# A change to a kernel

A Trainium2 kernel in raw Bass. Each change is traced through the code before it is run; then its result is given, and at the end why.

## The inputs

From the reference program:

~~~python
D_MODEL = 1024
BATCH = 1
SEQ = 512
DEPTH = 1
MEM_LEN = 256
NSA_HEADS = 8
NSA_HEAD_DIM = 64
NSA_KV_GROUPS = 2
NSA_HEADS_PER_GROUP = NSA_HEADS // NSA_KV_GROUPS
NSA_WIDTH = NSA_HEADS * NSA_HEAD_DIM
KV_WIDTH = NSA_KV_GROUPS * NSA_HEAD_DIM
NSA_GATE_WIDTH = NSA_HEADS * 3
CMP_BLOCK = 32
CMP_STRIDE = 16
CMP_HIDDEN = 256
SLC_BLOCK = 64
SLC_TOPN = 16
WINDOW = 512
Q_BLOCK = 128
FORCE_BONUS = 1e4
GMLP_WIDTH = 512
GMLP_GROUPS = 4
GMLP_GROUP_DIM = GMLP_WIDTH // GMLP_GROUPS
GMLP_CHUNK = 128
N_BRANCHES = 2
IN_SPLITS = (NSA_WIDTH, KV_WIDTH, KV_WIDTH, KV_WIDTH, KV_WIDTH, KV_WIDTH, KV_WIDTH,
             NSA_GATE_WIDTH, GMLP_WIDTH, GMLP_WIDTH, N_BRANCHES * D_MODEL)
IN_PROJ_WIDTH = NSA_WIDTH + 6 * KV_WIDTH + NSA_GATE_WIDTH + 2 * GMLP_WIDTH + N_BRANCHES * D_MODEL
XATTN_HEADS = 4
XATTN_HEAD_DIM = D_MODEL // XATTN_HEADS
PEER_HEADS = 8
PEER_KEYS = 128
PEER_EXPERTS = PEER_KEYS * PEER_KEYS
PEER_QUERY_DIM = 256
PEER_HALF = PEER_QUERY_DIM // 2
~~~

The reference program's inputs, by name, type and shape:

~~~text
x: float32 [1, 512, 1024]
mem: float32 [1, 256, 1024]
g_mix: float32 [1024]
w_in: float32 [1024, 4376]
cmp_pe_k: float32 [32, 64]
cmp_w1_k: float32 [2048, 256]
cmp_b1_k: float32 [256]
cmp_w2_k: float32 [256, 64]
cmp_pe_v: float32 [32, 64]
cmp_w1_v: float32 [2048, 256]
cmp_b1_v: float32 [256]
cmp_w2_v: float32 [256, 64]
gmlp_ln_g: float32 [512]
gmlp_ln_b: float32 [512]
gmlp_ws: float32 [4, 128, 128]
gmlp_bs: float32 [4, 128]
w_nsa_out: float32 [512, 1024]
w_gmlp_out: float32 [512, 1024]
w_mix_out: float32 [1024, 1024]
g_xattn: float32 [1024]
g_mem: float32 [1024]
w_xq: float32 [1024, 1024]
w_xkv: float32 [1024, 2048]
w_xo: float32 [1024, 1024]
g_peer: float32 [1024]
w_peer_q: float32 [1024, 2048]
peer_sub_keys: float32 [8, 2, 128, 128]
peer_u: float32 [16384, 1024]
peer_v: float32 [16384, 1024]
g_final: float32 [1024]
~~~

## The kernel

This version passes the check below. Parts that the changes do not touch are left out, as marked.

~~~python
import numpy as np
from contextlib import ExitStack
import concourse.bass as bass
from concourse import mybir
F32 = mybir.dt.float32
U32 = mybir.dt.uint32
ALU = mybir.AluOpType
ACT = mybir.ActivationFunctionType
AX = mybir.AxisListType
P = 128
S = 512
D = 1024
NT = S // P
KD = D // P
MEM = 256
NM = MEM // P
HEADS, DK, GROUPS = 8, 64, 2
BLOCK, STRIDE = 32, 16
NCMP = S // STRIDE - BLOCK // STRIDE + 1
HID = 256
GW = 512
XH, XD = 4, 256
PH, TOPK, KEYS = 8, 16, 128
EPS = 1e-6
NEG = -1e30
TINY = 1e-30
DK_SCALE = DK ** -0.5
XD_SCALE = XD ** -0.5
CHUNKS = [(0, 1), (1, NT - 1)]
N1 = NT - 1
PICKS0 = PH
GE = 4
NG = TOPK // GE
UG, VG = 4, 2
GE0 = 2
NG0 = TOPK // GE0
UG0, VG0 = 3, 2
ALL0 = PH * NG0
BESIDE_FROM, BESIDE_GROUPS = 2, 62
PROJECT_AT, SCORES_AT, TOPK_AT = 1, 3, 4
NSLOT = 4
def chunk_panels(ch):
    out = []
    for c in range(KD):
        if c % 4 == 0:
            out += [((ch, "nsa_out", c // 4), 0), ((ch, "gmlp_out", c // 4), 1)]
        out.append(((ch, "merge", c), 2 + c % 2))
    rest = [(ch, "mix", j) for j in range(4)] + [(ch, "xq", j) for j in range(4)] + [(ch, "xo", j) for j in range(4)]
    return out + [(p, i % NSLOT) for i, p in enumerate(rest)]
PRE = ([("q", j) for j in range(2)] + [("kvc", j) for j in range(2)] + [("kT",), ("vsw",)] +
       [("v", j) for j in range(2)] + [("w1k", j) for j in range(2)] + [("w1v", j) for j in range(2)] +
       [("u", j) for j in range(2)] + [("xkv", j) for j in range(8)])
PANELS = [(p, (i + 2) % NSLOT) for i, p in enumerate(PRE)] + chunk_panels(0) + chunk_panels(1)
def source_panel(name):
    if not isinstance(name[0], int):
        return PRE.index(name)
    _, key, j = name
    first = {"nsa_out": 0, "gmlp_out": 2, "merge": 4, "mix": 12, "xq": 16, "xo": 20}[key]
    return len(PRE) + first + j
def last_result(panel):
    if isinstance(panel[0], int):
        ch, key, j = panel
        n = CHUNKS[ch][1]
        return {"nsa_out": ("m1", ch, 4 * j + 3), "gmlp_out": ("m1", ch, 4 * j + 3), "merge": ("m1", ch, j),
                "mix": ("mix", ch, j // 2, n - 1), "xq": ("xqt", ch, 2 * j + 1), "xo": ("xo", ch, j // 2, n - 1)}[key]
    key, j = panel[0], panel[1] if len(panel) > 1 else 0
    return {"q": ("q", 2 * j + 1), "kvc": ("kvc", 2 * j + 1), "kT": ("kw",), "vsw": ("vsw", NT - 1),
            "v": ("v", NT - 1), "w1k": ("hid", 0), "w1v": ("hid", 1), "u": ("u", 2 * j + 1),
            "xkv": ("xk", 2 * j + 1) if j < 4 else ("xv", (j - 4) // 2, NM - 1)}[key]
def slot_turns():
    seen, last, out = [0] * NSLOT, [None] * NSLOT, {}
    for name, s in PANELS:
        out[name] = (s, seen[s], last[s])
        seen[s] += 1
        last[s] = name
    return out
NORMS = ([("mix", t) for t in range(NT)] + [("mem", t) for t in range(NM)] +
         [(k, t) for t0, n in CHUNKS for k in "xp" for t in range(t0, t0 + n)])
def items(ch):
    n = CHUNKS[ch][1]
    out = [("y", c) for c in range(KD)]
    out += [it for i in range(n) for it in (("mix", 0, i), ("mix", 1, i), ("nx", i))] + [("nx", n)]
    out += [("xq", c) for c in range(KD)] + [("xa", e) for e in range(XH * n + 3)]
    return out + [it for i in range(n) for it in (("xo", 0, i), ("xo", 1, i), ("np", i))] + [("np", n)]
def item_results(ch, item):
    k, i = item[0], item[1]
    t0, n = CHUNKS[ch]
    if k == "y":
        return [(r, ch, i) for r in ("a", "b", "m0", "m1")]
    if k in ("mix", "xo"):
        return [(k, ch, i, item[2])]
    if k in ("nx", "np"):
        if i == 0:
            return []
        m = NORMS.index((k[1], t0 + i - 1))
        return [("turn", m, 0), ("turn", m, 1)]
    if k == "xq":
        return [("xqt", ch, i)]
    out = [("xs", ch, i)] if i < XH * n else []
    if i >= 3 and (i - 3) % n == n - 1:
        out += [("xot", ch, (i - 3) // n, 0), ("xot", ch, (i - 3) // n, 1)]
    if 2 <= i < XH * n + 2:
        out.append(("xpt", ch, i - 2))
    return out
def interleaved():
    cost = {"y": 11, "mix": 7, "nx": 3, "xq": 5, "xa": 3, "xo": 7, "np": 5, "q1": 5, "s1": 4, "t1": 12}
    seq = items(1) + [("q1", 0), ("q1", 1), ("s1", 0), ("s1", 1)] + [("t1", i) for i in range(N1)]
    total, done, out = sum(cost[i[0]] for i in seq), 0, [[] for _ in range(ALL0)]
    for it in seq:
        out[BESIDE_FROM + done * (BESIDE_GROUPS - BESIDE_FROM) // total].append(it)
        done += cost[it[0]]
    return out
def psum_turns():
    names = []
    for m in range(NT):
        names += [("turn", m, 0), ("turn", m, 1)]
    names += [("q", c) for c in range(4)] + [("kvc", c) for c in range(4)] + [("ks",), ("kw",)]
    names += [("vsw", t) for t in range(NT)] + [("gates",)] + [("v", t) for t in range(NT)]
    names += [("hid", 0), ("hid", 1)] + [("u", c) for c in range(4)]
    names += [n for m in range(NT, NT + NM) for n in (("turn", m, 0), ("turn", m, 1))]
    names += [n for it in FIRST for n in step_results(it)]
    out, last, used = {}, [None] * 8, [0] * 8
    beside = [n for it in items(1) for n in item_results(1, it)]
    for group, banks in ((names, 8), (beside, 6)):
        for i, n in enumerate(group):
            b = i % banks
            out[n] = (b, used[b], last[b])
            used[b] += 1
            last[b] = n
        if banks == 8:
            last_before = list(last)
    return out, last_before, last
def units():
    return [(t, br, h) for t in range(NT) for br in (1, 2) for h in range(HEADS)]
PT_LAG, O_LAG = 2, 4
def step_results(it):
    k, i = it[0], it[1]
    if k == "item":
        return item_results(0, it[1:])
    if k == "cmp":
        return [("kcmp",), ("vcmp",)]
    if k == "c":
        out = [("cs", i, 0), ("cs", i, 1)] if i < NT else []
        out += [("co", i - 2)] if i >= 2 else []
        return out + ([("cpt", i - 1, 0), ("cpt", i - 1, 1)] if 1 <= i <= NT else [])
    if k == "att":
        nu = len(units())
        return ([("s", i)] if i < nu else []) + ([("o", i - O_LAG)] if i >= O_LAG else []) + \
               ([("pt", i - PT_LAG)] if PT_LAG <= i < nu + PT_LAG else [])
    return [it]
def spread(a, b, cost):
    def price(it):
        return cost[it[1] if it[0] == "item" else it[0]]
    out, total_a, total_b = [], sum(map(price, a)), sum(map(price, b))
    a, b, done_a, done_b = list(a), list(b), 0, 0
    while a or b:
        if not b or (a and done_a * total_b <= done_b * total_a):
            done_a += price(a[0])
            out.append(a.pop(0))
        else:
            done_b += price(b[0])
            out.append(b.pop(0))
    return out
def first_part():
    cost = {"spatial": 1, "c": 1, "xk": 1, "xv": 2, "att": 2, "ot": 2, "y": 2, "mix": 2, "nx": 5, "xq": 1, "xa": 2,
            "xo": 2, "np": 5}
    n0 = len(units()) // NT + O_LAG
    out = [("cmp", 0)]
    out += spread([("spatial", t) for t in range(NT)] + [("c", i) for i in range(NT + 2)],
                  [("xk", c) for c in range(KD)], cost)
    out += spread([("att", i) for i in range(n0)], [("xv", j, t) for j in range(2) for t in range(NM)], cost)
    out += spread([("att", i) for i in range(n0, len(units()) + O_LAG)],
                  [("ot", 0)] + [("item",) + it for it in items(0)], cost)
    return out + [("ot", t) for t in range(1, NT)]
FIRST = first_part()
def at_least(eng, sem, value):
    if not isinstance(value, int) or value > 0:
        eng.wait_ge(sem, value)
def stand(eng, sem, value):
    at_least(eng, sem, value)
    if not isinstance(value, int):
        eng.nop(nofuse=True)
class Chain:
    def __init__(self, eng, sem):
        self.eng, self.sem, self.base, self.n = eng, sem, 0, 0
    def step(self, ins):
        ins.then_inc(self.sem, 1)
        self.n += 1
    def join(self, but=0):
        stand(self.eng, self.sem, self.base + self.n - but)
    def link(self, ins):
        self.step(ins)
        self.join()
def hybrid_block(nc, x, mem, gains, w_panels, w_gates, cmp_pe, cmp_b1, cmp_w2, ln_gb, ws_t, bs, peer_w,
                 peer_u, peer_v, out):
    ctx = ExitStack()
    with ctx:
        BASE = 16640
        def at(name, shape, kb, dt=F32):
            return nc.alloc_sbuf_tensor_at(name, shape, dt, offset=BASE + int(kb * 1024))
        ctx.enter_context(nc.sbuf_tensor("arena", [P, 52992], F32))
        h = at("h", [P, NT, D], 0)
        hnT = at("hnT", [P, KD, S], 16)
        hnX = [at("hnX0", [P, KD, P], 172), at("hnX1", [P, KD, N1 * P], 16)]
        W = [at(f"W{s}", [P, 2048], 40 + 8 * s) for s in range(NSLOT)]
        small_at = [32.0]
        def small(name, shape, dt=F32):
            n = (int(np.prod(shape[1:])) * 4 + 31) // 32 * 32
            v = at(name, shape, small_at[0], dt)
            small_at[0] += n / 1024
            assert small_at[0] <= 40
            return v
        ident = small("ident", [P, P])
        wg = small("wg", [P, KD, 24])
        gates = small("gates", [P, NT, 24])
        pe_sb = small("pe_sb", [P, 2, BLOCK // 2])
        b1_sb = small("b1_sb", [P, 2, 2])
        w2_sb = small("w2_sb", [P, 2, 2, DK])
        hid_kb = small_at[0]
        hidT = small("hidT", [P, 2, 2, GROUPS * NCMP])
        kcT = small("kcT", [P, NCMP])
        vc = small("vc", [NCMP, GROUPS, DK])
        cmask = small("cmask", [P, NT, NCMP])
        ckeep = small("ckeep", [P, NT, NCMP])
        ssq = small("ssq", [P, 20])
        rms = small("rms", [P, 20])
        rinv = small("rinv", [P, 20])
        vsum = small("vsum", [P, 4, NT])
        cst = small("cst", [P, 4, HEADS])
        rmax = small("rmax", [P, 64])
        nmax = small("nmax", [P, 64])
        rsum = small("rsum", [P, 64])
        coef = small("coef", [P, 64])
        xst = small("xst", [P, 4, XH * NT])
        eps_col = small("eps_col", [P, 1])
        iota16 = small("iota16", [P, TOPK])
        qT = at("qT", [P, 4, S], 72)
        ksT = at("ksT", [P, S], 80)
        kwT = at("kwT", [P, S], 82)
        vsw = at("vsw", [P, NT, 2, P], 84)
        blk = at("blk", [P, 2, BLOCK // 2, GROUPS, NCMP], 88)
        vn = at("vn", [P, NT, GW], 96)
        oT = at("oT", [P, 4, S], 104)
        uT = at("uT", [P, 4, S], 112)
        sm = at("sm", [P, 3, S], 120)
        pr = at("pr", [P, 4, S], 126)
        pt = at("pt", [P, 3, S], 178)
        yT = [at("yT0", [P, KD, P], 160), at("yT1", [P, KD, N1 * P], 124)]
        otok = at("otok", [P, NT, GW], 136)
        causal = at("causal", [P, 7 * P], 184)
        ln_sb = at("ln_sb", [P, 2, GW], 203)
        wsT = at("wsT", [P, 4, P], 134)
        bs_sb = at("bs_sb", [P, 4, P], 188)
        gv = at("gv", [P, GW], 176)
        xn = at("xn", [P, 2, D], 96)
        sg = [at("sg0", [P, 2, P], 164), at("sg1", [P, 2, N1 * P], 180)]
        gb = [at(f"gain{n}", [P, D], kb) for n, kb in enumerate((168, 172, 199, 203, 199))]
        xkT = at("xkT", [P, KD, MEM], 88)
        xv = at("xv", [P, NM, D], 144)
        xqT = [at("xqT0", [P, KD, P], 152), at("xqT1", [P, KD, N1 * P], 104)]
        xoT = [at("xoT0", [P, KD, P], 160), at("xoT1", [P, KD, N1 * P], 124)]
        mnT = at("mnT", [P, KD, MEM], 152)
        mtok = at("mtok", [P, NM, D], 160)
        xpT = [at("xpT0", [P, NM, P], 165), at("xpT1", [P, NM, N1 * P], 176)]
        xp = at("xp", [P, 2, MEM], 100)
        xpn = at("xpn", [P, 2, MEM], 102)
        hp0 = at("hp0", [P, D], 168)
        hp1 = at("hp1", [P, N1, D], 104)
        pw = at("pw", [P, KD + 1, 2 * KEYS], 190)
        eidx = at("eidx", [P, N1 + 2, TOPK], hid_kb, U32)
        row_no = at("row_no", [P, N1 + 2, TOPK], hid_kb + 0.3125, U32)
        gate = at("gate", [P, N1 + 2, TOPK], hid_kb + 0.625)
        sc_rest = at("sc_rest", [P, 2, KEYS], 185)
        cand = at("cand", [P, TOPK, TOPK], 186)
        cand_rest = at("cand_rest", [P, TOPK * TOPK], 187)
        hot = at("hot", [P, 2, TOPK, TOPK], 187)
        hv = at("hv", [P, 2, TOPK], 189)
        hi = at("hi", [P, 2, TOPK], 189.125, U32)
        hif = at("hif", [P, 2, TOPK], 189.25)
        ij = at("ij", [P, 2, TOPK], 189.375, U32)
        ijf = at("ijf", [P, 2, TOPK], 189.5)
        sel = at("sel", [P, 2, TOPK], 189.625)
        best = at("best", [P, TOPK], 189.75)
        pos = at("pos", [P, TOPK], 189.8125, U32)
        ex = at("ex", [P, TOPK], 189.875)
        pst = at("pst", [P, 4], 189.9375)
        dot = at("dot", [P, TOPK], hid_kb - 1)
        gel = at("gel", [P, TOPK], hid_kb - 1 + 0.0625)
        wgt = at("wgt", [P, TOPK], hid_kb - 1 + 0.125)
        U0 = [at(f"U0_{g}", [P, GE0, D], kb) for g, kb in enumerate((72, 80, 136))]
        V0 = at("V0", [P, VG0, GE0, D], 152)
        pq0 = at("pq0", [P, 2, P], 179)
        U1 = at("U1", [P, UG * GE, D], 40)
        V1 = [at(f"V1_{g}", [P, GE, D], kb) for g, kb in enumerate((136, 120))]
        pq1 = at("pq1", [P, 2, N1 * P], 176)
        scs = at("scs", [P, N1, 2, KEYS], 180)
        diag1 = at("diag1", [P, 2, GE, P], 152)
        bank = ctx.enter_context(nc.psum_tensor("bank", [P, 8, 512], F32))
        PROJ0, SCORES0 = 6, 7
        PROJ1, SCORES1, OUT1 = 0, 1, 2
        def sem(name):
            return ctx.enter_context(nc.semaphore(name))
        panel_loaded = [sem(f"panel_loaded{s}") for s in range(NSLOT)]
        bank_filled = [sem(f"bank_filled{b}") for b in range(8)]
        x_loaded = [sem(f"x_loaded{t}") for t in range(NT)]
        gain_loaded = [sem(f"gain_loaded{n}") for n in range(5)]
        mem_loaded, small_loaded, consts_ready = sem("mem_loaded"), sem("small_loaded"), sem("consts_ready")
        rms_ready, normed, turned_act, turned_dve = sem("rms_ready"), sem("normed"), sem("turned_act"), sem("turned_dve")
        spatial_read, cs_read, co_read, s_read, a_read, b_read = (sem("spatial_read"), sem("cs_read"), sem("co_read"),
                                                                  sem("s_read"), sem("a_read"), sem("b_read"))
        q_ready, blk_ready, kt_ready, vsw_ready = sem("q_ready"), sem("blk_ready"), sem("kt_ready"), sem("vsw_ready")
        gates_ready, v_gelu, v_centred, v_std = sem("gates_ready"), sem("v_gelu"), sem("v_centred"), sem("v_std")
# ... lines 313 to 337 left out
        UNITS = units()
        BESIDE = interleaved()
        def panel(name, k, n):
            return W[slot_of[name][0]][:, :].rearrange("p (k n) -> p k n", k=k, n=n)
        def has_panel(eng, name):
            s, n, _ = slot_of[name]
            eng.wait_ge(panel_loaded[s], 16 * (n + 1))
        def need(eng, name):
            b, n, _ = bank_of[name]
            eng.wait_ge(bank_filled[b], n + 1)
            return bank[:, b, :]
        def nth(ch, j, i):
            return 2 * CHUNKS[0][1] * ch + 2 * i + j + 1
        def unit_no(ch, e):
            return XH * CHUNKS[0][1] * ch + e + 1
        def read_signal(name):
            key, i = name[0], name[1] if len(name) > 1 else 0
            j = name[2] if len(name) > 2 else 0
            if key in ("mix", "xo"):
                return {"mix": h1_ready, "xo": h2_ready}[key], nth(*name[1:])
            if key in ("a", "b", "m0", "m1", "xqt"):
                n = KD * i + j + 1
# ... lines 360 to 372 left out
        def free(ins, name):
            ins.then_inc(read_signal(name)[0], 1)
        def was_read(eng, name):
            eng.wait_ge(*read_signal(name))
        def norm_dst(m):
            kind, t = NORMS[m]
            if kind == "p":
                return hp0[:, :] if t == 0 else hp1[:, t - 1, :]
            return mtok[:, t, :] if kind == "mem" else xn[:, m % 2, :]
        def xn_free(eng, m):
            if NORMS[m][0] in ("mix", "x"):
                before = [b for b in range(m) if b % 2 == m % 2 and NORMS[b][0] in ("mix", "x")]
                if before:
                    need(eng, ("turn", before[-1], 1))
        def turned_dst(m, half):
            kind, t = NORMS[m]
            ks = slice(4 * half, 4 * half + 4)
            if kind == "mix":
                return hnT[:, ks, t * P:(t + 1) * P]
            if kind == "mem":
                return mnT[:, ks, t * P:(t + 1) * P]
            return hnX[0][:, ks, :] if t == 0 else hnX[1][:, ks, (t - 1) * P:t * P]
        def norm_no(kind, t):
            return NORMS.index((kind, t))
        def cols_of(ch):
            t0, n = CHUNKS[ch]
            return slice(t0 * P, (t0 + n) * P)
        def pick_no(hd, i):
            return PICKS0 + hd * N1 + i
        block = ctx.enter_context(nc.Block())
        @block.sync
        def _(sp):
            def gain(n):
                sp.dma_start(gb[n][:], gains[n, :].partition_broadcast(P)).then_inc(gain_loaded[n], 16)
# ... lines 407 to 429 left out
            gain(4)
            with sp.Fori(1, PH) as hd:
                sp.wait_ge(scores1_done, 2 * hd)
                sp.dma_start(pw[:], peer_w[bass.ds(hd, 1)].rearrange("o p k n -> (o p) k n")).then_inc(pw_loaded, 16)
# ... lines 434 to 438 left out
        def _(pool):
# ... lines 440 to 457 left out
            def gather(dst, table, slot, e, signal):
                pool.indirect_dma_start(dst, None, table, bass.IndirectOffsetOnAxis(
                    ap=row_no[:, slot, e:e + 1], axis=0)).then_inc(signal, 16)
            def take_picks(q, slot):
                stand(pool, picks_ready, q + 1)
                pool.tensor_copy(row_no[:, slot, :], eidx[:, slot, :]).then_inc(picks_taken, 1)
                stand(pool, picks_taken, q + 1)
            for G in range(ALL0 + 1):
                if G < ALL0 and G % NG0 == 0:
                    hd = G // NG0
                    at_least(pool, row0_added, (hd - 1) * TOPK)
                    take_picks(hd, N1 + hd % 2)
                for j in range(GE0):
                    if G < ALL0:
                        hd, k = divmod(G, NG0)
                        at_least(pool, dots0_done, GE0 * (G - UG0) + j + 1)
                        gather(U0[G % UG0][:, j, :], peer_u, N1 + hd % 2, k * GE0 + j, u0_loaded[G % UG0])
                    if G:
                        hd, k = divmod(G - 1, NG0)
                        at_least(pool, row0_added, GE0 * (G - 1 - VG0) + j + 1)
                        gather(V0[:, (G - 1) % VG0, j, :], peer_v, N1 + hd % 2, k * GE0 + j, v0_loaded[(G - 1) % VG0])
# ... lines 479 to 482 left out
                def rows_u(k):
                    stand(pool, dots1_done, b * NG + k - NG + 1)
                    for j in range(GE):
                        gather(U1[:, k * GE + j, :], peer_u, i, k * GE + j, u1_loaded[k])
                def rows_v(k):
                    stand(pool, v1_used, b * NG + k - VG + 1)
                    for j in range(GE):
                        gather(V1[k % VG][:, j, :], peer_v, i, k * GE + j, v1_loaded[k % VG])
# ... lines 491 to 501 left out
            for i in range(N1):
                batch(0, i)
            with pool.Fori(1, PH) as hd:
                for i in range(N1):
                    batch(hd, i)
        @block.tensor
        def _(pe):
            order = list(bank_of)
            def begin(name):
                assert order.pop(0) == name, name
                b, _, before = bank_of[name]
                if before:
                    was_read(pe, before)
                return bank[:, b, :]
            def filled(mm, name):
                mm.then_inc(bank_filled[bank_of[name][0]], 1)
            def all_turned(tiles):
                pe.wait_ge(turned_act, tiles)
                pe.wait_ge(turned_dve, tiles)
            def turn(m):
                pe.wait_ge(normed, m + 1)
                src = norm_dst(m)
                for half in range(2):
                    dst = begin(("turn", m, half))
                    for k in range(4):
                        kk = 4 * half + k
                        mm = pe.transpose(dst[:, k * P:(k + 1) * P], src[:, kk * P:(kk + 1) * P], ident[:])
                    filled(mm, ("turn", m, half))
            def product(name, w, act, k_tiles, width=512):
                dst = begin(name)[:, 0:width]
                for k in range(k_tiles):
                    mm = pe.matmul(dst, w(k), act(k), start=(k == 0), stop=(k == k_tiles - 1))
                filled(mm, name)
            def rows(name, act, first, j):
                dst = begin(name)
                for n in range(2):
                    pan = first[:-1] + (2 * j + n,)
                    has_panel(pe, pan)
                    w = panel(pan, KD, 256)
                    for k in range(KD):
                        mm = pe.matmul(dst[:, n * 256:(n + 1) * 256], act(k), w[:, k, :],
                                       start=(k == 0), stop=(k == KD - 1))
                filled(mm, name)
            def cols(key, first, c, act, width=512):
                pan = first[:-1] + (c // 2,)
                has_panel(pe, pan)
                w = panel(pan, KD, 256)
                product(key, lambda k: w[:, k, c % 2 * P:(c % 2 + 1) * P], act, KD, width)
            def hn(k):
                return hnT[:, k, :]
# ... lines 552 to 606 left out
            def spatial(t):
                pe.wait_ge(consts_ready, 7)
                pe.wait_ge(vn_ready, t + 1)
                dst = begin(("spatial", t))
                for g in range(4):
                    mm = pe.matmul(dst[:, g * P:(g + 1) * P], vn[:, t, g * P:(g + 1) * P], wsT[:, g, :],
                                   start=True, stop=True)
                filled(mm, ("spatial", t))
            def q_of(hd, t):
                g = hd // 4
                return qT[g * DK:(g + 1) * DK, hd % 4, t * P:(t + 1) * P]
# ... lines 618 to 673 left out
            def turn_output(t):
                pe.wait_ge(o_added, 16 * (t + 1))
                dst = begin(("ot", t))
                for k in range(4):
                    mm = pe.transpose(dst[:, k * P:(k + 1) * P], otok[:, t, k * P:(k + 1) * P], ident[:])
                filled(mm, ("ot", t))
            def item(ch, it):
# ... lines 681 to 683 left out
                if key == "y":
# ... lines 685 to 695 left out
                    for g in range(2):
                        product((f"m{g}", ch, i), lambda k: w[:, k, g * P:(g + 1) * P], lambda k: hnT[:, k, tok],
                                KD, n * P)
                elif key == "mix":
                    t = it[2]
                    pe.wait_ge(y_ready, KD * (ch + 1))
                    rows(("mix", ch, i, t), lambda k: yT[ch][:, k, t * P:(t + 1) * P], (ch, "mix", 0), i)
                elif key in ("nx", "np"):
                    if i:
                        turn(norm_no(key[1], t0 + i - 1))
                elif key == "xq":
                    all_turned(norm_no("x", t0 + n - 1) + 1)
                    cols(("xqt", ch, i), (ch, "xq", 0), i, lambda k: hnX[ch][:, k, :], n * P)
                elif key == "xa":
                    if i < XH * n:
                        hd, t = divmod(i, n)
# ... lines 712 to 725 left out
                    if 2 <= i < XH * n + 2:
# ... lines 727 to 730 left out
                        filled(mm, ("xpt", ch, i - 2))
                elif key == "xo":
                    t = it[2]
                    pe.wait_ge(xo_ready, KD * (ch + 1))
                    rows(("xo", ch, i, t), lambda k: xoT[ch][:, k, t * P:(t + 1) * P], (ch, "xo", 0), i)
            for it in FIRST:
                key, i = it[0], it[1]
# ... lines 738 to 748 left out
            def project0(hd):
                pe.wait_ge(pw_loaded, 16 * (hd + 1))
                at_least(pe, pq0_ready, hd)
                for p in range(2):
                    for k in range(KD):
                        mm = pe.matmul(bank[:, PROJ0, p * P:(p + 1) * P], pw[:, k, p * P:(p + 1) * P], hnX[0][:, k, :],
                                       start=(k == 0), stop=(k == KD - 1))
                mm.then_inc(proj0_done, 1)
            def scores0(hd):
                pe.wait_ge(pq0_ready, hd + 1)
                at_least(pe, gate_ready, hd)
                for p in range(2):
                    mm = pe.matmul(bank[:, SCORES0, p * KEYS:(p + 1) * KEYS], pq0[:, p, :], pw[:, KD, p * P:(p + 1) * P],
                                   start=True, stop=True)
                mm.then_inc(scores0_done, 1)
            def project1(hd, p):
                if p == 0:
                    pe.wait_ge(pw_loaded, 16 * (PH + hd + 1))
                at_least(pe, pq1_ready, 2 * hd + p)
                for k in range(KD):
                    mm = pe.matmul(bank[:, PROJ1, 0:N1 * P], pw[:, k, p * P:(p + 1) * P], hnX[1][:, k, :],
                                   start=(k == 0), stop=(k == KD - 1))
                mm.then_inc(proj1_done, 1)
            def scores1(hd, part):
                pe.wait_ge(pq1_ready, 2 * hd + 2)
                at_least(pe, sc_copied, 2 * hd + part)
                tiles = range(2) if part == 0 else range(2, N1)
                for t in tiles:
                    for p in range(2):
                        at_col = (t % 2 * 2 + p) * KEYS
                        mm = pe.matmul(bank[:, SCORES1, at_col:at_col + KEYS], pq1[:, p, t * P:(t + 1) * P],
                                       pw[:, KD, p * P:(p + 1) * P], start=True, stop=True)
                mm.then_inc(scores1_done, 1)
# ... lines 782 to 786 left out
            for G in range(ALL0):
                hd, k = divmod(G, NG0)
                if hd + 1 < PH and k == PROJECT_AT:
                    project0(hd + 1)
                if hd + 1 < PH and k == SCORES_AT:
                    scores0(hd + 1)
                for it in BESIDE[G]:
                    if it == ("q1", 0):
                        all_turned(len(NORMS))
                        for name in last_results:
                            was_read(pe, name)
                    if it[0] == "q1":
                        project1(0, it[1])
                    elif it[0] == "s1":
                        scores1(0, it[1])
                    elif it[0] != "t1":
                        item(1, it)
            pe.wait_ge(pq0_ready, PH)
            pe.wait_ge(gate_ready, PICKS0)
            def mix1(hd, i, k):
                b = hd * N1 + i
                pe.wait_ge(v1_loaded[k % VG], 16 * GE * (NG // VG * b + k // VG + 1))
                pe.wait_ge(diag1_ready, b * NG + k + 1)
                if k == 0:
                    at_least(pe, out1_added, b - N1 + 1)
                for j in range(GE):
                    for n in range(2):
                        mm = pe.matmul(bank[:, OUT1 + 2 * i + n, :], diag1[:, k % 2, j, :],
                                       V1[k % VG][:, j, n * 512:(n + 1) * 512],
                                       start=(k == 0 and j == 0), stop=(k == NG - 1 and j == GE - 1))
                mm.then_inc(v1_used, 1)
            def head(hd, more):
                for i in range(N1):
                    for k in range(NG):
                        mix1(hd, i, k)
                        if more and i == 0 and k in (0, 2):
                            project1(hd + 1, k // 2)
                        if more and i == 1 and k in (0, 2):
                            scores1(hd + 1, k // 2)
            head(0, True)
            with pe.Fori(1, PH - 1) as hd:
                head(hd, True)
            head(PH - 1, False)
        @block.scalar
        def _(act):
            link = Chain(act, act_chain)
            def rms_of(m, src, waste):
                link.link(act.activation(waste, src, ACT.Square, accum_out=ssq[:, m:m + 1]))
                act.activation(rms[:, m:m + 1], ssq[:, m:m + 1], ACT.Sqrt, bias=eps_col[:], scale=1.0 / D)\
                   .then_inc(rms_ready, 1)
            def copy_turned(m):
                src = need(act, ("turn", m, 0)).rearrange("p (k n) -> p k n", k=4)
                free(act.activation(turned_dst(m, 0), src, ACT.Copy), ("turn", m, 0))
# ... lines 840 to 874 left out
            def compressed(i):
                if i < NT:
                    act.wait_ge(cs_ready, i + 1)
                    act.activation(sm[:, i % 3, 0:HEADS * NCMP], sm[:, i % 3, 0:HEADS * NCMP], ACT.Exp,
                                   scale=DK_SCALE).then_inc(cexp_ready, 1)
                if 1 <= i <= NT:
                    if i >= 2:
                        need(act, ("co", i - 2))
                    for half in range(2):
                        src = need(act, ("cpt", i - 1, half))
                        free(act.activation(pt[0:NCMP, half, :], src[0:NCMP, :], ACT.Copy), ("cpt", i - 1, half))
# ... lines 886 to 900 left out
            def item(ch, it):
                key, i = it[0], it[1]
                t0, n = CHUNKS[ch]
                if key == "y":
                    at_least(act, y_ready, KD * ch + i)
                    for g in range(2):
                        src = need(act, (f"m{g}", ch, i))
                        free(act.activation(sg[ch][:, g, 0:n * P], src[:, 0:n * P], ACT.Sigmoid), (f"m{g}", ch, i))
                elif key in ("nx", "np"):
                    if i < n:
                        m = norm_no(key[1], t0 + i)
                        act.wait_ge(h1_ready if key == "nx" else h2_ready, nth(ch, 1, i))
                        xn_free(act, m)
                        rms_of(m, h[:, t0 + i, :], norm_dst(m))
                    if i:
                        copy_turned(norm_no(key[1], t0 + i - 1))
                elif key == "xq":
                    src = need(act, ("xqt", ch, i))
                    free(act.activation(xqT[ch][:, i, :], src[:, 0:n * P], ACT.Copy), ("xqt", ch, i))
                elif key == "xa":
                    if i < XH * n:
                        u = unit_no(ch, i)
# ... lines 923 to 948 left out
            def soft(q):
                act.wait_ge(soft_bias, q + 1)
                act.activation(ex[:], best[:], ACT.Exp, bias=pst[:, 0:1], accum_out=pst[:, 1:2])\
                   .then_inc(soft_exp, 1)
            def copy_query0(hd):
                act.wait_ge(proj0_done, hd + 1)
                act.activation(pq0[:].rearrange("p a n -> p (a n)"), bank[:, PROJ0, 0:2 * P], ACT.Copy)\
                   .then_inc(pq0_ready, 1)
            def next_head0(hd):
                act.wait_ge(scores0_done, hd + 1)
                act.dma_start(pw[:], peer_w[(hd + 1) % PH]).then_inc(pw_loaded, 16)
            def copy_query1(hd, p):
                act.wait_ge(proj1_done, 2 * hd + p + 1)
                act.activation(pq1[:, p, :], bank[:, PROJ1, 0:N1 * P], ACT.Copy).then_inc(pq1_ready, 1)
            def copy_scores1(hd, part):
                act.wait_ge(scores1_done, 2 * hd + part + 1)
                act.wait_ge(gate_ready, pick_no(hd, 0))
                tiles = slice(0, 2) if part == 0 else slice(2, N1)
                n = 2 * KEYS * (2 if part == 0 else N1 - 2)
                act.activation(scs[:, tiles, :, :].rearrange("p t a n -> p (t a n)"), bank[:, SCORES1, 0:n], ACT.Copy)\
                   .then_inc(sc_copied, 1)
            def diags(diag, slot, e0, count, signal):
                for j in range(count):
                    ins = act.activation(diag[:, slot, j, :], ident[:], ACT.Copy, scale=wgt[:, e0 + j:e0 + j + 1])
                ins.then_inc(signal, 1)
# ... lines 974 to 976 left out
            for G in range(ALL0):
                hd, k = divmod(G, NG0)
                e = k * GE0
                act.wait_ge(dots0_done, (G + 1) * GE0)
                act.activation(gel[:, e:e + GE0], dot[:, e:e + GE0], ACT.Gelu).then_inc(gelu0_done, 1)
                if hd + 1 < PH and k == PROJECT_AT:
                    copy_query0(hd + 1)
                if hd + 1 < PH and k == TOPK_AT:
                    next_head0(hd + 1)
                    soft(hd + 1)
                for it in BESIDE[G]:
                    if it[0] == "q1":
                        copy_query1(0, it[1])
                    elif it[0] == "s1":
                        copy_scores1(0, it[1])
                    elif it[0] == "t1":
                        soft(pick_no(0, it[1]))
                    else:
                        item(1, it)
            def gelus1(hd, i, k):
                act.wait_ge(dots1_done, (hd * N1 + i) * NG + k + 1)
                act.activation(gel[:, k * GE:(k + 1) * GE], dot[:, k * GE:(k + 1) * GE], ACT.Gelu)\
                   .then_inc(gelu1_done, 1)
            def diags1(hd, i, k):
                G = (hd * N1 + i) * NG + k
                act.wait_ge(w1_ready, G + 1)
                at_least(act, v1_used, G - 1)
                diags(diag1, k % 2, k * GE, GE, diag1_ready)
# ... lines 1005 to 1025 left out
            head(0, True)
            with act.Fori(1, PH - 1) as hd:
                head(hd, True)
            head(PH - 1, False)
            act.wait_ge(v1_used, PH * N1 * NG)
            for t in range(NT):
                if t:
                    act.wait_ge(out1_added, (PH - 1) * N1 + t)
                rms_of(len(NORMS) + t, h[:, t, :], V1[0][:, t, :])
        @block.vector
        def _(dve):
            link = Chain(dve, dve_chain)
            def normalise(m, src, gain, dst, signal):
                dve.wait_ge(rms_ready, m + 1)
                link.link(dve.reciprocal(rinv[:, m:m + 1], rms[:, m:m + 1]))
                dve.scalar_tensor_tensor(out=dst, in0=src, scalar=rinv[:, m:m + 1], in1=gain,
                                         op0=ALU.mult, op1=ALU.mult).then_inc(signal, 1)
            def norm(m):
                kind, t = NORMS[m]
                n = ("mix", "mem", "x", "p").index(kind)
                dve.wait_ge(gain_loaded[n], 16)
                xn_free(dve, m)
                normalise(m, (mtok if kind == "mem" else h)[:, t, :], gb[n][:], norm_dst(m), normed)
            def copy_turned(m):
                src = need(dve, ("turn", m, 1)).rearrange("p (k n) -> p k n", k=4)
                free(dve.tensor_copy(turned_dst(m, 1), src), ("turn", m, 1))
# ... lines 1052 to 1088 left out
            def compress():
                src = need(dve, ("kcmp",))
                free(dve.tensor_copy(kcT[:], src[:, 0:NCMP]), ("kcmp",))
                src = need(dve, ("vcmp",))
                free(dve.tensor_copy(vc[:].rearrange("p g n -> p (g n)"), src[0:NCMP, 0:GROUPS * DK]), ("vcmp",))
            def spatial(t):
                dve.wait_ge(u_ready, 4)
                src = need(dve, ("spatial", t))
                tmp = gv[:].rearrange("p (g n) -> p g n", g=4)
                at_least(dve, og_ready, t)
                free(dve.tensor_tensor(gv[:], src, bs_sb[:].rearrange("p g n -> p (g n)"), ALU.add), ("spatial", t))
                was_read(dve, ("spatial", t))
                cols = slice(t * P, (t + 1) * P)
                dve.tensor_tensor(uT[:, :, cols], tmp, uT[:, :, cols], ALU.mult).then_inc(og_ready, 1)
# ... lines 1103 to 1160 left out
            def item(ch, it):
# ... lines 1162 to 1164 left out
                if key == "y":
# ... lines 1166 to 1173 left out
                    dve.tensor_tensor(y, y, sg[ch][:, 1, 0:w], ALU.add).then_inc(y_ready, 1)
                elif key in ("mix", "xo"):
                    t = it[2]
                    src = need(dve, (key, ch, i, t))
                    part = h[:, t0 + t, i * 512:(i + 1) * 512]
                    free(dve.tensor_tensor(part, src, part, ALU.add), (key, ch, i, t))
                elif key in ("nx", "np"):
                    if i < n:
                        norm(norm_no(key[1], t0 + i))
                    if i:
                        copy_turned(norm_no(key[1], t0 + i - 1))
                elif key == "xa":
                    if i < XH * n:
                        u = unit_no(ch, i)
# ... lines 1188 to 1260 left out
            def topk0(hd):
                topk(hd, N1 + hd % 2, lambda p: bank[:, SCORES0, p * KEYS:(p + 1) * KEYS], scores0_done, hd + 1, hd - 1)
            def topk1(hd, i):
                topk(pick_no(hd, i), i, lambda p: scs[:, i, p, :], sc_copied, 2 * hd + (1 if i < 2 else 2),
                     pick_no(hd, i) - N1 + 1)
            def dots(u_rows, act_rows, e0, signal):
                for j in range(len(u_rows)):
                    ins = dve.tensor_tensor_reduce(out=u_rows[j], in0=u_rows[j], in1=act_rows, scale=1.0, scalar=0.0,
                                                   op0=ALU.mult, op1=ALU.add, accum_out=dot[:, e0 + j:e0 + j + 1])
                ins.then_inc(signal, 1)
            def weigh(slot, es, signal):
                dve.tensor_tensor(wgt[:, es], gel[:, es], gate[:, slot, es], ALU.mult).then_inc(signal, 1)
            def weigh0(G):
                dve.wait_ge(gelu0_done, G + 1)
                e = G % NG0 * GE0
                weigh(N1 + G // NG0 % 2, slice(e, e + GE0), w0_ready)
            def add_row0(G, j):
                if j == 0:
                    dve.wait_ge(v0_loaded[G % VG0], 16 * GE0 * (G // VG0 + 1))
                    dve.wait_ge(w0_ready, G + 1)
                e = G % NG0 * GE0 + j
                at_least(dve, row0_added, G * GE0 + j)
                dve.scalar_tensor_tensor(out=h[:, 0, :], in0=V0[:, G % VG0, j, :], scalar=wgt[:, e:e + 1],
                                         in1=h[:, 0, :], op0=ALU.mult, op1=ALU.add).then_inc(row0_added, 1)
            topk0(0)
            steps = peer.n
            for G in range(ALL0 + 1):
                hd, k = divmod(G, NG0)
                if G == 0:
                    dve.wait_ge(gate_ready, 1)
# ... lines 1291 to 1299 left out
                if G == ALL0:
                    break
                if hd + 1 < PH and k == TOPK_AT:
                    topk0(hd + 1)
                for it in BESIDE[G]:
                    if it[0] == "t1":
                        topk1(0, it[1])
                    elif it[0] not in ("q1", "s1"):
                        item(1, it)
            def add_out1(b, i):
                dve.wait_ge(v1_used, NG * (b + 1))
                src = bank[:, OUT1 + 2 * i:OUT1 + 2 * i + 2, :].rearrange("p n c -> p (n c)")
                dve.tensor_tensor(h[:, i + 1, :], src, h[:, i + 1, :], ALU.add).then_inc(out1_added, 1)
            def weigh1(hd, i, k):
                dve.wait_ge(gelu1_done, (hd * N1 + i) * NG + k + 1)
                weigh(i, slice(k * GE, (k + 1) * GE), w1_ready)
# ... lines 1316 to 1331 left out
            head(0, True)
            with dve.Fori(1, PH - 1) as hd:
                peer.base, peer.n = hd * (N1 * steps) + (PICKS0 + N1) * steps, 0
                head(hd, True)
            peer.base, peer.n = (PICKS0 + N1 * PH) * steps, 0
            head(PH - 1, False)
            add_out1(PH * N1 - 1, N1 - 1)
            dve.wait_ge(gain_loaded[4], 16)
            dve.wait_ge(dots1_done, PH * N1 * NG)
            for t in range(NT):
                normalise(len(NORMS) + t, h[:, t, :], gb[4][:], hp0[:] if t == 0 else hp1[:, t - 1, :], final_ready)
def _panels(w):
    k, n = w.shape
    wide = 2048 // (k // P)
    return np.ascontiguousarray(w.reshape(k // P, P, n // wide, wide).transpose(2, 1, 0, 3)).reshape(-1, P, 2048)
def kernel(**inputs):
    import concourse.bacc as bacc
    from concourse.bass_utils import run_bass_kernel_spmd
    a = {k: np.asarray(v) for k, v in inputs.items()}
    w_in = a["w_in"]
    q0, kc0, vc0, ks0, vs0, kw0, vw0, g0, u0, v0, m0 = [int(i) for i in np.cumsum(
        [0, 512, 128, 128, 128, 128, 128, 128, 24, 512, 512])]
    cols = []
# ... lines 1355 to 1364 left out
    win = _panels(w_in[:, cols])
    w1 = [np.ascontiguousarray(a[f"cmp_w1_{s}"].reshape(2, BLOCK // 4, P, HID).transpose(0, 2, 1, 3)).reshape(2, P, 2048)
          for s in "kv"]
    w_panels = np.concatenate([win[0:8], w1[0], w1[1], win[8:10], _panels(a["w_xkv"]), _panels(a["w_nsa_out"]),
                               _panels(a["w_gmlp_out"]), win[10:18], _panels(a["w_mix_out"]), _panels(a["w_xq"]),
                               _panels(a["w_xo"])])
    peer_w = a["w_peer_q"].reshape(KD, P, PH, 2 * KEYS).transpose(2, 1, 0, 3)
    keys = a["peer_sub_keys"].transpose(0, 3, 1, 2).reshape(PH, P, 1, 2 * KEYS)
    pe = [a[f"cmp_pe_{s}"].reshape(BLOCK // 2, 2, DK).transpose(1, 2, 0).reshape(P, BLOCK // 2) for s in "kv"]
    arrays = {
        "x": a["x"].reshape(S, D), "mem": a["mem"].reshape(MEM, D),
        "gains": np.stack([a[k] for k in ("g_mix", "g_mem", "g_xattn", "g_peer", "g_final")]),
        "w_panels": w_panels,
        "w_gates": w_in[:, g0:g0 + 24].reshape(KD, P, 24).transpose(1, 0, 2),
        "cmp_pe": np.stack(pe, axis=1),
        "cmp_b1": np.stack([a[f"cmp_b1_{s}"].reshape(2, P).T for s in "kv"], axis=1),
        "cmp_w2": np.stack([a[f"cmp_w2_{s}"].reshape(2, P, DK).transpose(1, 0, 2) for s in "kv"], axis=1),
        "ln_gb": np.stack([a["gmlp_ln_g"], a["gmlp_ln_b"]]),
        "ws_t": a["gmlp_ws"].transpose(2, 0, 1),
        "bs": a["gmlp_bs"],
        "peer_w": np.concatenate([peer_w, keys], axis=2),
        "peer_u": a["peer_u"], "peer_v": a["peer_v"],
    }
    nc = bacc.Bacc("TRN2", target_bir_lowering=False, num_devices=1)
    feed, args = {}, []
    for name, v in arrays.items():
        v = np.ascontiguousarray(v)
        feed[name + "_dram"] = v
        args.append(nc.dram_tensor(name + "_dram", v.shape, mybir.dt.from_np(v.dtype), kind="ExternalInput").ap())
    args.append(nc.dram_tensor("out_dram", (S, D), F32, kind="ExternalOutput").ap())
# ... lines 1395 to 1398 left out
~~~

## The check

Each version is built for the chip and then run in the instruction-level simulator with its race detector on. The run must end, and the outputs must be finite and agree with the reference within bounds. A version can fail by a data race, a semaphore race, a deadlock, NaN or inf, wrong values, a read of memory that it has not written, or a refusal by the build. The simulator fills memory that was never written with NaN and refuses most reads of bytes that still belong to an earlier tile. The race detector takes semaphore waits and drains, with what follows from them, as order. Queue order serves between TensorE's matmuls and transposes, except in the row-tile case below; on another engine it does not order a compute instruction's write after an earlier compute instruction's read, whatever the distance. It also counts as data races, when nothing orders them, two engines on one PSUM bank and 32-partition quadrant, reads included; two matmuls from different row tiles of one tiling mode into one bank and quadrant; and two Pool instructions in which different Q7 cores both read or both write the same 16 partitions, the cores being counted from each operand's start partition. A wait on an engine's compute instruction covers its earlier compute instructions. Most reads of SBUF or PSUM bytes last written under another tensor's name are refused, padding included.

## Change 1, to the kernel above

~~~diff
--- before.py
+++ after.py
@@ -103,7 +103,7 @@
         out.append(("xpt", ch, i - 2))
     return out
 def interleaved():
-    cost = {"y": 11, "mix": 7, "nx": 3, "xq": 5, "xa": 3, "xo": 7, "np": 5, "q1": 5, "s1": 4, "t1": 12}
+    cost = {"y": 11, "mix": 6, "nx": 1, "xq": 6, "xa": 3, "xo": 6, "np": 2, "q1": 4, "s1": 4, "t1": 13}
     seq = items(1) + [("q1", 0), ("q1", 1), ("s1", 0), ("s1", 1)] + [("t1", i) for i in range(N1)]
     total, done, out = sum(cost[i[0]] for i in seq), 0, [[] for _ in range(ALL0)]
     for it in seq:
~~~

### Trace

1. The diff has one hunk, in `interleaved()`. In `cost`, mix goes 7 to 6, nx 3 to 1, xq 5 to 6, xo 7 to 6, np 5 to 2, q1 5 to 4 and t1 12 to 13; y 11, xa 3 and s1 4 stay. No buffer, bank or semaphore is named. The table only sets which group G of `BESIDE` holds each item of chunk 1 and of the first PEER head on rows 1 to 3. All engines read the same `BESIDE`.

2. Item counts for chunk 1, n = 3: y 8, mix 6, nx 4, xq 8, xa 4*3+3 = 15, xo 6, np 4, then q1 2, s1 2, t1 3.
Old weights: 88+42+12+40+45+42+20 = 289 before q1, plus 10+8+36 = 343 in total.
New weights: 88+36+4+48+45+36+8 = 265 before q1, plus 8+8+39 = 320.

3. Placement is `BESIDE_FROM + done * (BESIDE_GROUPS - BESIDE_FROM) // total` = 2 + done*60//total.
- First y: G = 2 in both tables.
- First xq (new): done 128, 7680//320 = 24, G = 26.
- Last np (new): done 263, 15780//320 = 49, G = 51.
- q1,0: old 17340//343 = 50, G = 52; new 15900//320 = 49, G = 51.
- q1,1: new 16140//320 = 50, G = 52.
- s1: new done 273 and 277, both G = 53.
- t1: new done 281, 294, 307, so G = 54, 57, 59.
Every index is below ALL0 = 64, so no list overflow arises. Sequence order is unchanged; only the position against the head steps moves.

4. Does reordering against the banks harm the chunk 1 items? `psum_turns` takes its order from `items(1)`, not from `cost`, and `begin` asserts that same order. Banks 0 to 5 rotate with `was_read`. Panels come in the fixed `PANELS` order. PROJ0 and SCORES0 are banks 6 and 7, apart from those. The weights do not alter these turns, so this question closes.

5. Does q1 in G = 51 still meet its inputs? G = 51 is hd 6, k 3, since NG0 = 8. On the tensor engine `scores0(7)` is issued there because k == SCORES_AT. Then the item q1,0 runs `all_turned(len(NORMS))`, the `was_read` waits and `project1(0, 0)`, whose first line is `pe.wait_ge(pw_loaded, 16 * (PH + hd + 1))` = 144, nine loads.

6. Which loads make nine? `project0(hd)` waits for 16*(hd+1), so heads 0 to 7 are loads one to eight; head 7 needs 128. The printed `next_head0(hd)` loads `peer_w[(hd + 1) % PH]`; with argument 7 it loads head 0 again, the ninth load. Its place is `if hd + 1 < PH and k == TOPK_AT`, with TOPK_AT = 4 and hd = 6: G = 52. The sync loop loads only after `scores1_done` reaches 2*hd, at least 2, and those scores come after project1. The start of the load sequence is left out, but an extra early load would make `project0`'s counts mean different heads.

7. Can the scalar engine reach G = 52 while the tensor engine waits? Its loop processes `BESIDE[51]` before entering G = 52. The item q1,0 there calls `copy_query1(0, 0)`, beginning `act.wait_ge(proj1_done, 1)`. The only source of `proj1_done` is the end of `project1`, behind the 144 wait. The DMA that would raise `pw_loaded` to 144 is issued from this same scalar stream, later. The Trainium skill states that a semaphore wait for a DMA happens on the issuing sequencer before dispatch, and the scalar queue is strict FIFO, so the later `dma_start` cannot pass the wait.
The cycle is: tensor engine waits for load nine; load nine follows the scalar wait; the scalar wait needs the tensor engine's product.

8. With the old table, q1,0 sat in G = 52. There the scalar engine runs `next_head0(7)` before its `BESIDE[52]` loop, and `scores0(7)` was issued at G = 51, so load nine arrives. The old placement had no group to spare, which accounts for the earlier pass.

9. Could the vector or Pool engine break the cycle? The vector engine skips q1 and may enter `topk0(7)` at G = 52, but neither it nor Pool has a printed increment of `proj1_done` or load of `pw`. `soft(7)` also sits behind the stuck scalar wait. The cycle stands.

10. Weighing: the s1 and t1 moves come after the stall and cannot be met. No data hazard was found earlier, because item order and waits are unchanged. The q1 item one group too early closes a wait cycle on every schedule. Forecast: the run hangs in group 51.

Verdict before the run: it deadlocks (chance of passing: 2 in 100).

### Result

The version deadlocked.

~~~text
DeadlockException: Deadlock detected!
simulate(): machine quiescent with 47 timeline(s) still parked — deadlock:
  core 0 I-10738: parked on SemWait { wait: SyncWait { sync_type: semaphore, id: 194, ant_name: Some("scores1_done"), wait_mode: sem_ge_reg, wait_value: None, wait_reg: Some("SP_tmp_318") }, receive_overhead_ns: 0 }
  core 0 I-1252: parked on SemWait { wait: SyncWait { sync_type: semaphore, id: 185, ant_name: Some("row0_added"), wait_mode: sem_ge_imm, wait_value: Some(105), wait_reg: None }, receive_overhead_ns: 8 }
  core 0 I-5284: parked on SemWait { wait: SyncWait { sync_type: semaphore, id: 168, ant_name: Some("pw_loaded"), wait_mode: sem_ge_imm, wait_value: Some(144), wait_reg: None }, receive_overhead_ns: 29 }
[cut]
~~~

## Trying a fix

Steps 5 to 7 found this fault. The message's `pw_loaded` wait for 144 is `project1(0, 0)` in group 51, before load nine. The first `q1` must fall in group 52 or later; widening `BESIDE_GROUPS` does that and keeps every new weight.

~~~diff
--- before.py
+++ after.py
@@ -37,5 +37,5 @@
 UG0, VG0 = 3, 2
 ALL0 = PH * NG0
-BESIDE_FROM, BESIDE_GROUPS = 2, 62
+BESIDE_FROM, BESIDE_GROUPS = 2, 63
 PROJECT_AT, SCORES_AT, TOPK_AT = 1, 3, 4
 NSLOT = 4
~~~

The first `q1` moves to 2 + 265*61//320 = 52, where the scalar engine issues `next_head0(7)` before its `BESIDE[52]` items, so 144 is reachable. The second `q1` falls in 53, both `s1` in 54, and `t1` in 55, 58 and 60, all below 64. Item and bank order stay fixed. The remaining risk is a left-out line that depends on the exact group of an item, which seems small. Chance of passing: 93 in 100.

The patched version passed the check.

The pass confirms that `q1` in group 52 lets the wait for 144 be met, and that the later groups up to 60 are accepted; the patched version was not run on a chip. The patch cures the fault: it breaks the wait cycle and adds no wait. It keeps all new weights but spreads chunk 1 over one group more, so some items fall in a later group. No assert in `interleaved()` guards the bound against the next table.

## Why change 1 failed

The deciding rule is program order on each engine: a wait in an earlier group cannot be met when meeting it needs, here through the tensor engine, a DMA that the same engine issues in a later one. It stands in the code's tensor and scalar loops over G, and the Trainium skill on debugging hangs names unsatisfiable waits as a cause, so a chip would hang too; not run. Before the change only the old weights protected these lines, by placing the first `q1` in the group of `TOPK_AT`.

The trace in hindsight. Steps 3 and 5 to 7 decided it, and they hold. Recounted, the totals 343 and 320 and the groups 26, 51, 52, 53, 54, 57 and 59 hold. Step 1's "All engines read the same `BESIDE`" is loose, since in the printed lines only the tensor, scalar and vector streams read it. Step 6 counted the early loads from the waits of `project0`, because the start of the load sequence is left out; the hang at that wait and the pass of the patched version bear the count out. Step 9 is borne out as well: the Pool engine was itself parked, on `row0_added`, a wait it reaches in group 55.

To carry over. When a cost table moves work between groups of several engines' unrolled loops, recompute the group of each item that waits on a DMA, and check that the engine issuing that DMA reaches it before its own wait on the item's result.
